# A change to a kernel

A Trainium2 kernel in raw Bass. Each change is traced through the code before it is run; then its result is given, and at the end why.

## The inputs

From the reference program:

~~~python
D_MODEL = 1024
BATCH = 1
SEQ = 128
DEPTH = 2
DEC_BATCH = 1
DEC_SEQ = 512
PAST_LEN = 128
GRID_W = 64
H_A = 4
Q_RANK = 192
KV_RANK = 128
NOPE_A = 64
ROPE_A = 32
V_A = 64
H_B = 4
P_B = 64
G_B = 2
N_B = 64
D_CONV = 5
SSD_CHUNK = 128
D_B = H_B * P_B
CONV_CH = D_B + 2 * G_B * N_B
H_C = 4
K_C = 64
V_C = 64
HGRN_CHUNK = 16
D_C = H_C * V_C
H_D = 4
KV_D = 2
G_D = H_D // KV_D
HD_D = 64
WINDOW = 128
ATTN_BLOCK = 128
ROPE_BASE = 10000.0
D_MIX = H_A * V_A + D_B + D_C + H_D * HD_D
D_FF = 2816
N_SUB = 3
ALPHA = (2 * DEPTH) ** 0.25
BETA = (8 * DEPTH) ** -0.25
EPS = 1e-6
F_MIN = 1e-6
IN_SIZES = (Q_RANK, KV_RANK, ROPE_A,
            D_B, CONV_CH, 2 * H_B,
            H_C * K_C, 2 * H_C * K_C, D_C, D_C,
            H_D * HD_D, KV_D * HD_D, KV_D * HD_D)
D_IN = sum(IN_SIZES)
IN_SPLITS = tuple(int(v) for v in np.cumsum(IN_SIZES)[:-1])
F32 = jnp.float32
NEG = -1e30
kernel_name = 'hybrid_diffusion_prefix_trunk_step'
~~~

The reference program's inputs, by name, type and shape:

~~~text
x_prompt: float32 [1, 128, 1024]
x_sample: float32 [1, 512, 1024]
cache_a_ckv: float32 [1, 2, 128, 128]
cache_a_krope: float32 [1, 2, 128, 32]
state_b_ssm: float32 [1, 2, 2, 4, 64, 64]
state_c_hgrn: float32 [1, 2, 2, 4, 64, 64]
cache_d_k: float32 [1, 2, 128, 2, 64]
cache_d_v: float32 [1, 2, 128, 2, 64]
c: float32 [1, 1024]
c_ctx: float32 [1024]
w_mod: float32 [2, 1024, 9216]
b_mod: float32 [2, 9216]
ln_g: float32 [2, 3, 1024]
ln_b: float32 [2, 3, 1024]
ffn_w_gu: float32 [2, 2, 1024, 5632]
ffn_w_down: float32 [2, 2, 2816, 1024]
w_in: float32 [2, 1024, 2920]
w_out: float32 [2, 1024, 1024]
mla_q_norm: float32 [2, 192]
mla_kv_norm: float32 [2, 128]
mla_w_uq: float32 [2, 192, 384]
mla_w_ukv: float32 [2, 128, 512]
ssd_conv_w: float32 [2, 5, 512]
ssd_conv_b: float32 [2, 512]
ssd_a_log: float32 [2, 2, 4]
ssd_dt_bias: float32 [2, 2, 4]
ssd_d: float32 [2, 2, 4]
ssd_norm: float32 [2, 256]
hgrn_lb_logits: float32 [2, 2, 256]
hgrn_norm: float32 [2, 256]
gqa_sink: float32 [2, 4]
~~~

## The kernel

This version passes the check below. Parts that the changes do not touch are left out, as marked.

~~~python
from contextlib import ExitStack
import numpy as np
import concourse.bass as bass
from concourse import mybir
from concourse.alu_op_type import AluOpType as ALU
F32 = mybir.dt.float32
F32R = mybir.dt.float32r
I32 = mybir.dt.int32
ACT = mybir.ActivationFunctionType
AX_X = mybir.AxisListType.X
P = 128
D_MODEL, DEPTH, LAT, CTX, PAST = 1024, 2, 512, 128, 128
TOK = LAT + CTX
EXT = TOK + PAST
KT_M = D_MODEL // P
# ... lines 16 to 28 left out
LEVELS = 7
SLOT = 8 * 512
SEGS = ((0, 0, LAT), (2, LAT, CTX))
C_CQ, C_CKV, C_Z, C_BC, C_DT = 0, 192, 352, 864, 1120
C_CQH, C_FB, C_G, C_DQ, C_DK = 1128, 1640, 2152, 2408, 2664
R_BMOD, R_LNG, R_LNB = 0, 72, 96
R_QN, R_KVN, R_CW, R_CB, R_SN, R_HN = 0, 2, 3, 33, 39, 41
ROWS1, ROWS2 = 120, 43
FG = FT // 2
GROUP_JOBS = FG + KT_M
FFN_JOBS = 2 * GROUP_JOBS
# ... lines 40 to 46 stand in the diff
    def put(name, a):
        nonlocal width
        b = np.zeros((P, a.shape[1]), np.float32)
        b[:a.shape[0]] = a
        parts.append(b)
        at[name] = (width, a.shape[1])
# ... lines 53 to 55 left out
    def rope(dim):
# ... lines 57 to 60 left out
        for a, pos in enumerate((row, col)):
# ... lines 62 to 70 left out
    put("ones", np.ones((P, P)))
    put("block", (i[:, None] // 64 == i[None, :] // 64).astype(np.float32))
    cos, sin, swap = rope(ROPE)
    ca, sa, pa = np.ones((QK_A, LAT)), np.zeros((QK_A, LAT)), np.zeros((QK_A, QK_A))
# ... lines 75 to 83 left out
    for d in range(2):
        for ct in range(2):
            for p in range(P):
                sel[d * 4 + ct * 2 + p // 64, d * 2 + ct, p] = 1
    put("sel", sel.reshape(8, 4 * P))
    masks = [np.eye(P)]
    for lev in range(1, LEVELS + 1):
        m = 2 ** (lev - 1)
# ... lines 92 to 96 left out
def plan_layer():
    fills = [(f"mod{i}", 1) for i in range(MOD_NORM)] + [("zx", 1), ("bc", 8)]
    fills += [(f"mod{i}", 1) for i in range(MOD_NORM, MOD_FILLS)]
    fills += [("g", 1), ("qf", 1), ("fi", 1), ("a", 1), ("d", 5), ("o0", 1), ("o1", 1)]
    number, total, loaded = {}, [0, 0], []
    for n, (name, k) in enumerate(fills):
        number[name] = n
# ... lines 104 to 110 stand in the diff
    units = []
    for kind in "AD":
        for t in (0, 1, 2, 3, None):
            for h in range(4):
                if t is None:
                    units.append(dict(kind=kind, h=h, q=LAT, lo=4, hi=5, cache=False, t=None, tiles=[4]))
                    continue
                lo, hi = (0, 4) if kind == "A" else (max(t - 1, 0), min(t + 2, 4))
                units.append(dict(kind=kind, h=h, q=t * P, lo=lo, hi=hi, cache=True, t=t,
                                  tiles=list(range(lo, hi)) + [5]))
    return number, loaded, job, units
def trunk_kernel(nc, a, consts, const_at):
    number, loaded_at, job, units = plan_layer()
    with ExitStack() as ctx:
# ... lines 125 to 128 left out
        banks = ctx.enter_context(nc.psum_tensor("banks", [P, 8, 512], F32))
# ... lines 130 to 137 left out
        MOD = sb("mod", 144)[:].rearrange("p (s w m g) -> p s w m g", s=3, w=3, m=8)
# ... lines 139 to 153 left out
        with ExitStack() as mixers:
            def msb(name, cols):
                return mixers.enter_context(nc.sbuf_tensor(name, [P, cols], F32))
            H = msb("h_mod", KT_M * TOK)[:].rearrange("p (k t) -> p k t", k=KT_M)
            mixed = msb("mixed", KT_M * TOK)
            MIX = mixed[:].rearrange("p (k t) -> p k t", k=KT_M)
# ... lines 160 to 176 left out
        GATE, SQX = view(2 * FG * TOK + 2 * RAW, 2, TOK), view(0, KT_M, TOK)
        Q, KF, KB, PF, SE, SI, PB = (view(i * 1280, 2, TOK) for i in range(7))
# ... lines 179 to 207 left out
        ident, ones, block1 = cc("ident"), cc("ones"), cc("block")
# ... lines 209 to 236 left out
        def w_slot(name, k, c):
            return W[:, number[name] % 2, 0:k * c].rearrange("p (k c) -> p k c", k=k)
        def chain(eng, signal):
            count = [0]
            def link(ins):
                count[0] += 1
                ins.then_inc(signal, 1)
                eng.wait_ge(signal, count[0])
# ... lines 245 to 251 left out
        def _(sp):
# ... lines 253 to 261 left out
            with sp.Fori(0, DEPTH) as l:
# ... lines 263 to 303 left out
                for d in range(2):
                    for ct in range(2):
                        at = (d * 2 + ct) * P
                        sp.dma_start(S0B[:, at:at + P].rearrange("p (h n) -> p h n", h=2),
                                     a["state_b_ssm"][0, l, d, 2 * ct:2 * ct + 2].rearrange("h p n -> p h n")).then_inc(small, 16)
                        at //= 2
                        sp.dma_start(S0C[:, at:at + 64],
                                     a["state_c_hgrn"][0, l, d, 2 * ct:2 * ct + 2].rearrange("h k v -> (h k) v")).then_inc(small, 16)
# ... lines 312 to 341 left out
                sp.wait_ge(s["w_used"], MOD_FIRST - 1)
# ... lines 343 to 393 left out
                sp.sem_inc(go, 1)
# ... lines 395 to 400 left out
        def _(pe):
            mm = nc.tensor.matmul
# ... lines 403 to 414 left out
            with pe.Fori(0, DEPTH) as l:
# ... lines 416 to 418 left out
                def weights(name):
                    pe.wait_ge(w_loaded[number[name] % 2], loaded_at[number[name]])
# ... lines 421 to 431 left out
                def used():
                    pe.wait_ge(s["done"], dense_count[0])
                    pe.sem_inc(s["w_used"], 1)
                def side(name, w, c0, m):
                    k = SIDE.index(name)
                    if k:
                        pe.wait_ge(s["side_freed"], k)
                    if name == "vd":
                        for c in range(NCH):
                            ins = product(banks[:, 6 + c // 4, (c % 4) * P:(c % 4) * P + P],
                                          [(H[:, k, c * P:(c + 1) * P], w[:, k, c0:c0 + m]) for k in range(8)])
                    else:
                        for b, t0, n in SEGS:
                            ins = product(banks[0:m, 6 + b // 2, 0:n], [(w[:, k, c0:c0 + m], H[:, k, t0:t0 + n]) for k in range(8)])
                    ins.then_inc(s["side_done"], 1)
                def side_used(name):
                    pe.wait_ge(s["side_done"], SIDE.index(name) + 1)
                    pe.sem_inc(s["w_used"], 1)
                dense_count = [0]
                def run(name, *args):
                    dense(name, *args)
                    dense_count[0] = job[name] + 1
                def mod_fill(i, bank=6):
                    weights(f"mod{i}")
                    w = w_slot(f"mod{i}", 8, 512)
                    product(banks[0:2, bank, :], [(SC[:, k, :], w[:, k, :]) for k in range(8)]).then_inc(s["mod_row"], 1)
                    pe.wait_ge(s["mod_row"], i + 1)
                    pe.sem_inc(s["w_used"], 1)
                    pe.wait_ge(s["mrow_copied"], i + 1)
                    if i == MOD_FIRST:
                        pe.wait_ge(s["centred"], 4)
                    for m in range(4):
                        at = 256 + (4 * i + m) * 2
                        ins = nc.tensor.transpose(banks[:, 7, at:at + 2], MROW[:, m * P:(m + 1) * P], ident[0:2, 0:2])
                    ins.then_inc(s["mod_turned"], 1)
# ... lines 467 to 473 left out
                def ffn(sub):
                    def split_product(b0, par, c0, width, hi, lo, kt, last_hidden=0):
# ... lines 476 to 480 left out
                        for i, (hf, k) in enumerate(order):
# ... lines 482 to 484 left out
                            for w, x in ((wlo, hi), (whi, lo), (whi, hi)):
                                ins = mm(banks[:, b0 + hf, 0:HALF], w[:, k, :], x[:, k, t], start=w is wlo and k == 0,
                                         stop=w is whi and x is hi and k == kt - 1, skip_group_check=True)
# ... lines 488 to 492 left out
                    def first_gate_up(par):
                        whi, wlo = (x[par].rearrange("p (w k c) -> p w k c", w=2, k=KT_M) for x in (WHI, WLO))
                        for k in range(KT_M):
                            pe.wait_ge(s["h_lo"], 8 * (sub // 2) + k + 1)
                            for g in range(2):
                                for hf in range(2):
                                    t = slice(hf * HALF, (hf + 1) * HALF)
                                    out = banks[:, 4 * par + 2 * g + hf, 0:HALF]
                                    mm(out, wlo[:, g, k], HHI[:, k, t], start=k == 0, stop=False, skip_group_check=True)
                                    mm(out, whi[:, g, k], HLO[:, k, t], start=False, stop=False, skip_group_check=True)
                                    ins = mm(out, whi[:, g, k], HHI[:, k, t], start=False, stop=k == KT_M - 1, skip_group_check=True)
# ... lines 504 to 530 left out
                    mean_product(sub)
                def mean_product(sub):
                    pe.wait_ge(s["x_summed"], KT_M * (sub + 1))
                    for b, t0, n in SEGS:
                        ins = mm(banks[:, 6 + b // 2, 0:n], ones, GATE[:, 0, t0:t0 + n], start=True, stop=True)
                    ins.then_inc(s["mean_ready"], 1)
# ... lines 537 to 545 stand in the diff
                ffn(0)
                layer_norm(0)
                weights("zx")
                w = w_slot("zx", 8, 512)
                for k in range(KT_M):
                    pe.wait_ge(s["modded"], 8 + k + 1)
                    for ct in range(2):
                        for b, t0, n in SEGS:
                            ins = mm(banks[:, slot(job[f"x{ct}"]) + b, 0:n], w[:, k, 256 + ct * P:256 + (ct + 1) * P],
                                     H[:, k, t0:t0 + n], start=k == 0, stop=k == KT_M - 1, skip_group_check=True)
                        if k == KT_M - 1:
                            ins.then_inc(s["done"], 1)
                run("dt", W_DT, 0, 8, H, 8)
                weights("bc")
                w2 = w_slot("bc", 8, 512)
                for g, name in enumerate(("b0", "b1", "c0", "c1")):
                    run(name, w2, g * P, P, H, 8)
                def spread(d):
                    j = job[f"sel{d}"]
                    slot_free(j)
                    mm(banks[:, slot(j), :], sel[:, d, :], DT_B[:, 0, 0:LAT], start=True, stop=True)
                    mm(banks[:, slot(j) + 1, :], sel[:, d, :], DT_B[:, 1, 0:LAT], start=True, stop=True)
                    mm(banks[:, slot(j) + 2, 0:P], sel[:, d, :], DT_B[:, 0, LAT:TOK], start=True, stop=True)
                    mm(banks[:, slot(j) + 2, P:2 * P], sel[:, d, :], DT_B[:, 1, LAT:TOK], start=True, stop=True).then_inc(s["done"], 1)
                run("z0", w, 0, P, H, 8)
                pe.wait_ge(s["bc_ready"], 2)
                for c in range(NCH):
                    if c >= 2:
                        pe.wait_ge(s["v_ready"], c - 1)
                    for ct in range(2):
                        ins = nc.tensor.transpose(banks[:, 6 + c % 2, ct * P:(ct + 1) * P], XT[:, ct, c * P:(c + 1) * P], ident)
# ... lines 577 to 579 left out
                spread(1)
                run("z1", w, P, P, H, 8)
                used()
                pe.sem_inc(s["w_used"], 1)
                spread(2)
                spread(3)
# ... lines 586 to 592 stand in the diff
                        if lev == 0:
                            pe.wait_ge(s["level_k"], mx + 1)
                            q, k = Q, KL
                        else:
                            pe.wait_ge(s["prods"], 3 * (LEVELS * mx + lev))
                            q, k = QL, KL
                        for c in range(NCH):
                            n = (mx * (LEVELS + 1) + lev) * NCH + c
                            if n - mx * (LEVELS + 1) * NCH >= 3:
                                pe.wait_ge(s["att_used"], n - 2)
                            for h in (0, 2, 1, 3):
                                rows = slice(64 * (h % 2), 64 * (h % 2) + 64)
                                cols = slice(c * P, (c + 1) * P)
                                ins = mm(banks[:, 2 * (n % 3) + h % 2, (h // 2) * P:(h // 2 + 1) * P], k[rows, h // 2, cols],
# ... lines 607 to 629 stand in the diff
                        if c >= 4:
                            pe.wait_ge(s["k_copied"], NCH * mx + c - 3)
                        for d in range(4):
# ... lines 633 to 645 stand in the diff
                            pe.wait_ge(s["cs_used"], 4 * mx + t - 1)
                        for d in range(4):
                            c = 4 if t == 3 else (t, 3 - t)[d // 2]
                            ct = d % 2
# ... lines 650 to 657 stand in the diff
                        ins.then_inc(s["ft_turned"], 1)
                    pe.wait_ge(s["sin_ready"], mx + 1)
                    j = job[f"y{mx}"]
                    b0 = slot(j)
                    for ct in range(2):
                        for c in range(NCH):
                            out = banks[:, b0 + ct, c * P:(c + 1) * P] if c < 4 else banks[:, b0 + 2, ct * P:(ct + 1) * P]
                            for hh in range(2):
                                h = 2 * ct + hh
                                ins = mm(out[64 * hh:64 * hh + 64], V[:, c, h * 64:(h + 1) * 64], ATT[:, c, 2 * hh + ct, :],
                                         start=True, stop=c == 4, skip_group_check=True)
                            if c < 4:
                                cols = slice(c * P, (c + 1) * P)
                                mm(out, SIN[:, c, ct, :], PF[:, ct, cols], start=False, stop=False, skip_group_check=True)
                                ins = mm(out, SIN[:, c, 2 + ct, :], SI[:, ct, cols], start=False, stop=True, skip_group_check=True)
                    ins.then_inc(s["done"], 1)
                    if mx == 0:
                        side("hq1", w_slot("qf", 8, 512), P, P)
                        pe.wait_ge(s["ft_ready"], 1)
                    pe.wait_ge(s["ysq"], mx + 1)
                    j = job[f"ms{mx}"]
                    slot_free(j)
                    for ct in range(2):
                        mm(banks[:, slot(j) + ct, :], block1, SQ[:, ct, 0:LAT], start=True, stop=True)
                        ins = mm(banks[:, slot(j) + 2, ct * P:(ct + 1) * P], block1, SQ[:, ct, LAT:TOK], start=True, stop=True)
# ... lines 683 to 689 stand in the diff
                w = w_slot("fi", 8, 512)
                run("f2", w, 0, P, H, 8)
                run("f3", w, P, P, H, 8)
                j = job["iv"]
                slot_free(j)
                for c in range(NCH):
                    out = banks[:, slot(j) + c // 2, (c % 2) * 256:(c % 2) * 256 + 256]
                    ins = product(out, [(H[:, k, c * P:(c + 1) * P], w[:, k, 256:512]) for k in range(8)])
# ... lines 698 to 704 left out
                for b, t0, n in SEGS:
                    mm(banks[:, slot(j) + b, 0:n], ones, SQA[:, 0, t0:t0 + n], start=True, stop=False)
                    ins = mm(banks[:, slot(j) + b, 0:n], ones[0:64, :], SQA[0:64, 1, t0:t0 + n], start=False, stop=True)
                ins.then_inc(s["done"], 1)
                side("vd", w_slot("d", 8, 512), 3 * P, P)
                side_used("vd")
# ... lines 711 to 713 left out
                for b, t0, n in SEGS:
                    ins = mm(banks[:, slot(j) + b, 0:n], ones, SQA[:, 0, t0:t0 + n], start=True, stop=True)
                ins.then_inc(s["done"], 1)
                pe.wait_ge(s["side_freed"], len(SIDE))
# ... lines 718 to 722 left out
                def rotate(n):
# ... lines 724 to 729 left out
                    mm(banks[0:rows, 6, :], (cc("swap_a", QK_A) if rows == QK_A else cc("swap_d")), ap, start=True, stop=True).then_inc(s["rot_done"], 1)
                for h in range(4):
# ... lines 732 to 734 left out
                    for b, t0, n in SEGS:
                        out = banks[0:QK_A, slot(j) + b, 0:n]
                        mm(out, W_UQ[:, 0, cols], CQN[:, 0, t0:t0 + n], start=True, stop=False)
                        ins = mm(out, W_UQ[0:64, 1, cols], CQN[0:64, 1, t0:t0 + n], start=False, stop=True)
# ... lines 739 to 741 left out
                for h in range(4):
# ... lines 743 to 745 left out
                    mm(banks[0:NOPE, slot(j), :], wk, CKN[:, 0:LAT], start=True, stop=True)
                    mm(banks[0:NOPE, slot(j) + 2, 0:256], wk, CKN[:, LAT:EXT], start=True, stop=True).then_inc(s["done"], 1)
# ... lines 748 to 795 left out
                for u in range(len(units) + 4):
                    if u < len(units):
# ... lines 798 to 802 left out
                        for i in range(len(un["tiles"])):
# ... lines 804 to 812 left out
                             for t in un["tiles"]]
                        product(banks[:, 6 + g % 2, h * 64:(h + 1) * 64],
                                [(PTS[:, u % 2, i * P:(i + 1) * P], vt) for i, vt in enumerate(v)]).then_inc(s["pv_done"], 1)
# ... lines 816 to 833 left out
                pe.sem_inc(arrived, 1)
# ... lines 835 to 852 left out
        def _(act):
            def f(out, in_, func=ACT.Copy, **kw):
                return nc.scalar.activation(out, in_, func, **kw)
            act.wait_ge(init_lb, 1)
            f(LBT[:, 0:8], LBT[:, 0:8], ACT.Exp).then_inc(init_lb, 1)
            f(SC, LBT[:, 8:24].rearrange("p (g k) -> p k g", g=2), ACT.Silu).then_inc(init_cond, 1)
            with act.Fori(0, DEPTH) as l:
                link = chain(act, s["act_chain"])
                def finish(ins, signal, value):
                    ins.then_inc(signal, 1)
                    act.wait_ge(signal, value)
# ... lines 864 to 872 left out
                def mod_row(i, bank=6):
                    act.wait_ge(s["mod_row"], i + 1)
                    if i:
                        act.wait_ge(s["mod_turned"], i)
                    f(MROW, banks[0:2, bank, :]).then_inc(s["mrow_copied"], 1)
# ... lines 878 to 882 left out
                def modulate(sub):
                    act.wait_ge(s["mod_ready"], 1 + (sub == 2))
                    for m in range(KT_M):
# ... lines 886 to 891 left out
                        for g, (b, t0, n) in enumerate(SEGS):
                            ins = f(dst[:, t0:t0 + n], X[:, m, t0:t0 + n], ACT.Identity,
                                    scale=MOD[:, sub, 1, m, g:g + 1], bias=MOD[:, sub, 0, m, g:g + 1])
# ... lines 895 to 900 left out
                def ffn(sub):
                    def gate(par, c, n, hid, dst, split_next):
                        act.wait_ge(s["f_done"], n + 1)
                        act.wait_ge(s["hid_lo"], hid)
                        f(GATE[:, c], banks[:, 4 * par:4 * par + 2, 0:HALF], ACT.Silu).then_inc(s["gated"], 1)
# ... lines 906 to 923 left out
                def layer_norm(sub, meanwhile=None):
                    for i in range(4):
                        act.wait_ge(s["centred"], 4 * sub + i + 1)
                        f(SQX[:, 2 * i:2 * i + 2, :], X[:, 2 * i:2 * i + 2, :], ACT.Square).then_inc(s["squared"], 1)
# ... lines 928 to 938 left out
                act.wait_ge(s["w_used"], MOD_FIRST)
# ... lines 940 to 948 left out
                def conv_silu(i):
                    act.wait_ge(s["conv_out"], i + 1)
                    bias = PT2[:, R_CB + i:R_CB + i + 1]
                    f(conv_dst[i][:, 0:LAT], CONV[:, 0:LAT], ACT.Silu, bias=bias)
                    finish(f(conv_dst[i][:, LAT:TOK], CONV[:, LAT + 4:644], ACT.Silu, bias=bias), s["bc_ready"], i + 1)
                r, e, w1, lg = (DTW[:, k, :] for k in range(4))
                for i, name in enumerate(conv_jobs):
# ... lines 956 to 960 left out
                    finish(f(CPAD[:, i % 2, 6 + LAT:6 + TOK], group_cols(j, 2, CTX)), s["conv_in"], i + 1)
                    act.sem_inc(freed[j % 2], 1)
                    if i >= 1:
                        conv_silu(i - 1)
                    if i == 2:
                        act.wait_ge(s["dt_step"], 2)
                        link(f(e, r, ACT.Abs))
                        finish(f(e, e, ACT.Exp, scale=-1.0), s["dt_step"], 3)
                    if i == 3:
                        act.wait_ge(s["dt_step"], 4)
                        finish(f(lg, w1, ACT.Ln), s["dt_step"], 5)
                conv_silu(5)
                evacuate("z0", both("z0", ZS[:, 0]), ACT.Silu)
                for c in range(NCH):
                    act.wait_ge(s["xt_turned"], c + 1)
                    finish(f(V[:, c, :], banks[:, 6 + c % 2, 0:256]), s["v_ready"], c + 1)
                for d in range(4):
                    j = job[f"sel{d}"]
                    act.wait_ge(s["done"], j + 1)
                    dst = (PF, SI)[d // 2][:, d % 2]
                    f(dst[:, 0:LAT], banks[:, slot(j) + 1, :])
                    finish(f(dst[:, LAT:TOK], banks[:, slot(j) + 2, P:2 * P]), s["adt_copied"], d + 1)
                    if d == 1:
                        evacuate("z1", both("z1", ZS[:, 1]), ACT.Silu)
                act.sem_inc(s["gla_act"], 1)
                def side_out(name, dst, func=ACT.Copy, rows=P):
                    act.wait_ge(s["side_done"], SIDE.index(name) + 1)
                    if name == "vd":
                        f(VD_LAT, banks[:, 6, :].rearrange("p (c n) -> p c n", n=P))
                        ins = f(VD_CTX, banks[:, 7, 0:P])
                    else:
                        for b, t0, n in SEGS:
                            ins = f(dst[:, t0:t0 + n], banks[0:rows, 6 + b // 2, 0:n], func)
                    ins.then_inc(s["side_freed"], 1)
                side1 = (("cq0", CQ[:, 0]), ("cq1", CQ[0:64, 1], ACT.Copy, 64), ("ckv", KVR), ("kr", KR[0:QK_A], ACT.Copy, QK_A),
                         ("qd0", QD[:, 0]), ("qd1", QD[:, 1]), ("kd", KD))
                def gla(mx):
                    act.wait_ge(s["excl_zero"], mx + 1)
                    for lev in range(1, LEVELS + 1):
                        m = 2 ** (lev - 1)
                        act.wait_ge(s["att_done"], (mx * (LEVELS + 1) + lev) * NCH)
                        if lev > 1:
                            act.wait_ge(s["sums"], 4 * (LEVELS * mx + lev - 1))
                        (q1, q2), (k1, k2) = halves(QL, m), halves(KL, m)
                        for dst, src in ((q1, halves(SI, m)[0]), (q2, halves(PF, m)[1]),
# ... lines 1006 to 1013 stand in the diff
                    act.wait_ge(s["sums"], 4 * LEVELS * (mx + 1))
                    ends = lambda ap, i: ap.rearrange("p k (c i) -> p k c i", i=P)[:, :, :, i]
                    link(f(DEC[:, 0], ends(PF, P - 1), ACT.Exp))
                    link(f(DEC[:, 1], ends(SI, 0), ACT.Exp))
# ... lines 1018 to 1032 stand in the diff
                        act.wait_ge(s["side_freed"], len(SIDE) - 1)
                        f(SQA[:, 0], CQ[:, 0], ACT.Square).then_inc(s["aq_sq"], 1)
                        f(SQA[0:64, 1], CQ[0:64, 1], ACT.Square).then_inc(s["aq_sq"], 1)
                    act.wait_ge(s["y_ready"], mx + 1)
                    f(SQ, Y, ACT.Square).then_inc(s["ysq"], 1)
                    if mx == 0:
                        side_out("hq1", Q[:, 1])
                    j = job[f"ms{mx}"]
                    act.wait_ge(s["done"], j + 1)
                    b0 = slot(j)
                    link(f(RB[:, :, 0:LAT], banks[:, b0:b0 + 2, :], ACT.Ln, scale=1.0 / 64, bias=eps))
                    link(f(RB[:, :, LAT:TOK], banks[:, b0 + 2, 0:256].rearrange("p (k n) -> p k n", k=2), ACT.Ln, scale=1.0 / 64, bias=eps))
                    act.sem_inc(freed[j % 2], 1)
# ... lines 1046 to 1052 stand in the diff
                        f((PF, SI)[i // 2][:, i % 2, t0:t0 + n], group_cols(j, b, n), ACT.Sigmoid)
                        ins = f((KF, KB)[i // 2][:, i % 2, t0:t0 + n], group_cols(j, b, n), ACT.Sigmoid, scale=-1.0)
                    finish(ins, s["f_raw"], i + 1)
                    act.sem_inc(freed[j % 2], 1)
                j = job["iv"]
                b0 = slot(j)
                pair = lambda ap: ap.rearrange("p (c n) -> p c n", n=256)
                evacuate("iv", [(pair(banks[:, b0, :]), V[:, 0:2, :]), (pair(banks[:, b0 + 1, :]), V[:, 2:4, :]),
                                (banks[:, b0 + 2, 0:256], V[:, 4, :])])
                act.wait_ge(s["f_ready"], 4)
                link(f(PF, PF, ACT.Ln))
                link(f(SI, SI, ACT.Ln))
                act.sem_inc(s["gla_act"], 1)
                gla(1)
                for n, (name, size) in enumerate((("msq", Q_RANK), ("mskv", KV_RANK))):
# ... lines 1068 to 1073 left out
                    for b, t0, k in SEGS:
                        link(f(RA[:, t0:t0 + k], group_cols(j, b, k), ACT.Ln, scale=1.0 / size, bias=eps))
                    act.sem_inc(freed[j % 2], 1)
                    finish(f(RA, RA, ACT.Exp, scale=-0.5), s["aq_rstd"], n + 1)
                    if n == 0:
                        side_out("vd", None)
# ... lines 1080 to 1083 left out
                finish(f(KD[:, TOK:EXT], banks[:, 7, 2 * P:3 * P]), s["cache_ready"], 1)
# ... lines 1085 to 1093 left out
                act.sem_inc(s["attn_in_act"], 1)
                act.wait_ge(s["new_turned"], 1)
                finish(f(NEWROWS[:, 0:2 * P + QK_A], banks[:, 7, 0:2 * P + QK_A]), s["new_ready"], 1)
# ... lines 1097 to 1099 left out
                def probs(u):
                    un = units[u]
                    n = len(un["tiles"]) * P
# ... lines 1103 to 1109 left out
                    f(PRB[:, u % 2, 0:n], src, ACT.Exp, scale=scale_of(un), bias=sc[:, 1:2], accum_out=sc[:, 2:3]).then_inc(s["expd"], 1)
# ... lines 1111 to 1114 left out
                    n = len(un["tiles"]) * P
# ... lines 1116 to 1123 left out
                act.sem_inc(arrived, 1)
                act.wait_ge(go, l + 1)
        @blockctx.vector
        def _(dve):
# ... lines 1128 to 1141 left out
            v.tensor_tensor(LBW[:], LBT[:, 0:4], LBT[:, 4:8], ALU.add).then_inc(init_lb, 1)
# ... lines 1143 to 1145 left out
            v.tensor_tensor(LBN[:], LBT[:, 4:8], LBW[:], ALU.mult).then_inc(init_lb, 1)
            v.memset(LB[:], 0.0).then_inc(init_lb, 1)
            dve.wait_ge(init_lb, 6)
            with dve.Fori(0, DEPTH) as l:
                link = chain(dve, s["dve_chain"])
                def finish(ins, signal, value):
                    ins.then_inc(signal, 1)
                    dve.wait_ge(signal, value)
# ... lines 1154 to 1164 left out
                def modulation(r0, r1, turned):
                    dve.wait_ge(s["mod_turned"], turned)
                    rows = MOD.rearrange("p s w m g -> p (s w m) g")[:, r0:r1]
                    link(v.tensor_tensor(rows, banks[:, 7, 256 + 2 * r0:256 + 2 * r1].rearrange("p (r g) -> p r g", g=2),
                                         bc(PT1[:, r0:r1].unsqueeze(2), [P, r1 - r0, 2]), ALU.add))
# ... lines 1170 to 1173 left out
                dve.sem_inc(s["mod_ready"], 1)
# ... lines 1175 to 1180 left out
                def scale_residual(sub):
                    dve.wait_ge(s["modded"], 8 * (sub + 1))
                    link(v.tensor_scalar(X, X, float(ALPHA), None, ALU.mult))
                def add_up(sub, m):
                    if m == 0:
                        dve.sem_inc(s["x_summed"], 1)
                    else:
                        finish(v.tensor_tensor(GATE[:, 0], X[:, 0] if m == 1 else GATE[:, 0], X[:, m], ALU.add), s["x_summed"], KT_M * sub + m + 1)
                def residual(name, sub, m):
                    j = job[name]
                    dve.wait_ge(s["done"], j + 1)
                    for g, (b, t0, n) in enumerate(SEGS):
                        ins = v.scalar_tensor_tensor(out=X[:, m, t0:t0 + n], in0=group_cols(j, b, n), scalar=MOD[:, sub, 2, m, g:g + 1],
                                                     in1=X[:, m, t0:t0 + n], op0=ALU.mult, op1=ALU.add)
# ... lines 1195 to 1197 left out
                def ffn(sub):
                    def hidden(par, c, hid, hi, lo, split_next):
                        dve.wait_ge(s["gated"], hid + 1)
                        v.tensor_tensor(GATE[:, c].rearrange("p (h t) -> p h t", h=2), GATE[:, c].rearrange("p (h t) -> p h t", h=2),
                                        banks[:, 4 * par + 2:4 * par + 4, 0:HALF], ALU.mult).then_inc(s["product"], 1)
                        dve.wait_ge(s["product"], hid + 1)
                        dve.sem_inc(f_freed[par], 1)
# ... lines 1205 to 1207 left out
                    for g in range(2):
# ... lines 1209 to 1218 left out
                        for m in range(KT_M):
# ... lines 1220 to 1224 left out
                            for src, t0, cols, grp in ((banks[:, b, 0:HALF], 0, HALF, 0), (banks[:, b + 1, 0:LAT - HALF], HALF, LAT - HALF, 0),
                                                       (banks[:, b + 1, LAT - HALF:HALF], LAT, CTX, 1)):
                                ins = v.scalar_tensor_tensor(out=X[:, m, t0:t0 + cols], in0=src, scalar=MOD[:, sub, 2, m, grp:grp + 1],
                                                             in1=X[:, m, t0:t0 + cols], op0=ALU.mult, op1=ALU.add)
# ... lines 1229 to 1232 left out
                def layer_norm(sub, meanwhile=None):
                    dve.wait_ge(s["mean_ready"], sub + 1)
                    for i in range(4):
                        for b, t0, n in SEGS:
                            x2 = X[:, 2 * i:2 * i + 2, t0:t0 + n]
                            ins = v.scalar_tensor_tensor(out=x2, in0=bc(banks[:, 6 + b // 2, 0:n].unsqueeze(1), [P, 2, n]),
                                                         scalar=-1.0 / D_MODEL, in1=x2, op0=ALU.mult, op1=ALU.add)
# ... lines 1240 to 1249 stand in the diff
                    dve.wait_ge(s["centred"], 4 * sub + 4)
                    for m in range(KT_M):
                        link(v.tensor_tensor(X[:, m, :], X[:, m, :], RS[:], ALU.mult))
                        v.tensor_scalar(X[:, m, :], X[:, m, :], PT1[:, R_LNG + 8 * sub + m:R_LNG + 8 * sub + m + 1],
                                        PT1[:, R_LNB + 8 * sub + m:R_LNB + 8 * sub + m + 1], ALU.mult, ALU.add).then_inc(s["affine"], 1)
# ... lines 1255 to 1269 left out
                for i in range(6):
# ... lines 1271 to 1273 left out
                    for tap in range(TAPS):
                        src = CPAD[:, i % 2, tap:tap + 644]
                        wt = PT2[:, R_CW + 6 * tap + i:R_CW + 6 * tap + i + 1]
                        if tap == 0:
                            link(v.tensor_scalar(CONV, src, wt, None, ALU.mult))
                        else:
                            ins = v.scalar_tensor_tensor(out=CONV, in0=src, scalar=wt, in1=CONV, op0=ALU.mult, op1=ALU.add)
                            if tap < TAPS - 1:
                                link(ins)
                            else:
                                finish(ins, s["conv_out"], i + 1)
                    if i == 1:
                        j = job["dt"]
                        dve.wait_ge(s["done"], j + 1)
                        for b, t0, n in SEGS:
                            link(v.tensor_scalar(r[:, t0:t0 + n], group_cols(j, b, n, 8), DTP[:, 0:1], None, ALU.add))
                        dve.sem_inc(freed[j % 2], 1)
                        dve.sem_inc(s["dt_step"], 1)
                    if i == 2:
                        dve.wait_ge(s["dt_step"], 3)
                        finish(v.tensor_scalar(w1, e, 1.0, None, ALU.add), s["dt_step"], 4)
                    if i == 3:
                        dve.wait_ge(s["dt_step"], 5)
                        t2 = DT_B[:, 0]
                        link(v.tensor_scalar(t2, w1, -1.0, None, ALU.add))
                        link(v.tensor_tensor(e, e, t2, ALU.subtract))
                        link(v.reciprocal(w1, w1))
                        link(v.tensor_tensor(e, e, w1, ALU.mult))
                        link(v.tensor_tensor(lg, lg, e, ALU.add))
                        link(v.scalar_tensor_tensor(out=DT_B[:, 0], in0=r, scalar=0.0, in1=lg, op0=ALU.max, op1=ALU.add))
                        finish(v.tensor_scalar(DT_B[:, 1], DT_B[:, 0], DTP[:, 3:4], None, ALU.mult), s["dt_ready"], 1)
                dve.wait_ge(s["bc_ready"], 6)
                for d in range(4):
                    j = job[f"sel{d}"]
                    dve.wait_ge(s["adt_copied"], d + 1)
                    ct = d % 2
                    for b, t0, n in SEGS:
                        ins = v.tensor_tensor((KF, KB)[d // 2][:, ct, t0:t0 + n], group_cols(j, b, n), BB[:, ct, t0:t0 + n], ALU.mult)
# ... lines 1312 to 1318 stand in the diff
                    def merge(lev):
                        mask = bc(masks[:, lev, :].unsqueeze(1).unsqueeze(1), [P, 2, 2, P])
                        for c in range(NCH):
                            n = (mx * (LEVELS + 1) + lev) * NCH + c
                            dve.wait_ge(s["att_done"], n + 1)
                            v.copy_predicated(ATT[:, c].rearrange("p (a b) n -> p a b n", a=2), mask,
                                              banks[:, 2 * (n % 3):2 * (n % 3) + 2, 0:256].rearrange("p a (b n) -> p a b n", b=2)).then_inc(s["att_used"], 1)
                    merge(0)
                    for lev in range(1, LEVELS + 1):
                        m = 2 ** (lev - 1)
                        at = LEVELS * mx + lev
                        dve.wait_ge(s["exps"], 4 * at)
                        v.tensor_tensor(QL, QL, Q, ALU.mult).then_inc(s["prods"], 1)
# ... lines 1332 to 1343 stand in the diff
                    for x, y in ((KF, SE), (KB, PB)):
                        v.tensor_tensor(x, x, y, ALU.mult).then_inc(s["fin_prod"], 1)
                    dve.wait_ge(s["sin_zero"], mx + 1)
                    if mx == 0:
                        dve.wait_ge(s["s0_turned"], 1)
                        src = banks[:, 6, 0:256].rearrange("p (d n) -> p d n", d=4)
# ... lines 1350 to 1355 left out
                    dve.sem_inc(s["s0_ready"], 1)
                    for t in range(4):
                        dve.wait_ge(s["cs_done"], 4 * mx + t + 1)
                        cs = banks[:, 4 + t % 2, :].rearrange("p (d n) -> p d n", d=4)
                        for hh in range(2):
                            rows = slice(64 * hh, 64 * hh + 64)
                            if t == 3:
                                link(v.tensor_copy(FIN[rows, :].rearrange("p (d n) -> p d n", d=4), cs[rows, :, rows]))
                                continue
                            for d in range(4):
                                src_c, dst_c = (t, t + 1) if d < 2 else (3 - t, 2 - t)
                                link(v.scalar_tensor_tensor(out=SIN[rows, dst_c, d, rows], in0=SIN[rows, src_c, d, rows],
                                                            scalar=DEC[rows, d // 2, d % 2, src_c:src_c + 1], in1=cs[rows, d, rows],
                                                            op0=ALU.mult, op1=ALU.add))
                        dve.sem_inc(s["cs_used"], 1)
                    dve.sem_inc(s["fin_out"], 1)
                    dve.sem_inc(s["sin_ready"], 1)
# ... lines 1373 to 1376 left out
                    for src, cols in parts:
                        if mx == 1:
                            link(v.tensor_copy(Y[:, :, cols], src))
                        else:
                            for ct in range(2):
                                link(v.scalar_tensor_tensor(out=Y[:, ct, cols], in0=XT[:, ct, cols], scalar=DS[:, ct:ct + 1],
                                                            in1=src[:, ct], op0=ALU.mult, op1=ALU.add))
                    dve.sem_inc(freed[j % 2], 1)
                    if mx == 0:
                        link(v.tensor_tensor(Y, Y, ZS, ALU.mult))
                    dve.sem_inc(s["y_ready"], 1)
                    dve.wait_ge(s["y_rstd"], mx + 1)
                    g0 = (R_SN, R_HN)[mx]
                    for ct in range(2):
                        dst = MIX[:, 2 + ct] if mx == 0 else Y[:, ct]
                        link(v.scalar_tensor_tensor(out=dst, in0=Y[:, ct], scalar=PT2[:, g0 + ct:g0 + ct + 1], in1=RB[:, ct],
                                                    op0=ALU.mult, op1=ALU.mult))
                    if mx == 1:
                        link(v.tensor_tensor(MIX[:, 4:6], Y, MIX[:, 4:6], ALU.mult))
                    dve.sem_inc(s["mixed_ready"], 1)
                gla(0)
                for i in range(4):
                    dve.wait_ge(s["f_raw"], i + 1)
                    d, ct = i // 2, i % 2
# ... lines 1401 to 1407 left out
                for ct, rows in ((0, P), (1, 64)):
                    v.scalar_tensor_tensor(out=CQN[0:rows, ct], in0=CQ[0:rows, ct], scalar=PT2[0:rows, R_QN + ct:R_QN + ct + 1],
                                           in1=RA[0:rows], op0=ALU.mult, op1=ALU.mult).then_inc(s["aq_norm"], 1)
                dve.wait_ge(s["aq_rstd"], 2)
                v.scalar_tensor_tensor(out=CKN[:, 0:TOK], in0=KVR, scalar=PT2[:, R_KVN:R_KVN + 1], in1=RA,
                                       op0=ALU.mult, op1=ALU.mult).then_inc(s["akv_norm"], 1)
# ... lines 1414 to 1422 left out
                    n = len(un["tiles"]) * P
# ... lines 1424 to 1432 left out
                for u in range(len(units) + 4):
# ... lines 1434 to 1439 left out
                    if u % 4 == 1:
# ... lines 1441 to 1446 left out
                        v.tensor_tensor(ON[:, g % 2].rearrange("p (h n) -> p h n", h=4),
                                        banks[:, 6 + g % 2, 0:256].rearrange("p (h n) -> p h n", h=4),
                                        bc(sc[:, 5].unsqueeze(2), [P, 4, 64]), ALU.mult).then_inc(s["on_ready"], 1)
# ... lines 1450 to 1462 left out
                dve.sem_inc(arrived, 1)
# ... lines 1464 to 1469 left out
        def _(pool):
# ... lines 1471 to 1473 left out
            with pool.Fori(0, DEPTH) as l:
# ... lines 1475 to 1478 left out
                pool.sem_inc(s["pads"], 1)
                sums_done = [0]
                for mx in range(2):
# ... lines 1482 to 1484 left out
                    pool.sem_inc(s["sin_zero"], 1)
# ... lines 1486 to 1489 left out
                    pool.sem_inc(s["excl_zero"], 1)
                    for lev in range(1, LEVELS + 1):
                        m = 2 ** (lev - 1)
                        nb = 2 * TOK // (2 * m)
                        pool.wait_ge(s["exps"], 4 * (LEVELS * mx + lev))
# ... lines 1495 to 1501 left out
                pool.sem_inc(arrived, 1)
# ... lines 1503 to 1526 left out
~~~

## The check

Each version is built for the chip and then run in the instruction-level simulator with its race detector on. The run must end, and the outputs must be finite and agree with the reference within bounds. A version can fail by a data race, a semaphore race, a deadlock, NaN or inf, wrong values, a read of memory that it has not written, or a refusal by the build. The simulator fills memory that was never written with NaN and refuses most reads of bytes that still belong to an earlier tile.

## Change 1, to the kernel above

~~~diff
--- before.py
+++ after.py
@@ -40,7 +40,7 @@
 HALF = TOK // 2
 RAW = 2 * KT_M * P
 MOD_FILLS, MOD_FIRST, MOD_NORM = 18, 10, 12
-SIDE = ("g0", "g1", "hq0", "hq1", "cq0", "cq1", "ckv", "kr", "qd0", "qd1", "kd", "vd")
+SIDE = ("g0", "g1", "hq0", "f0", "hq1", "cq0", "cq1", "ckv", "kr", "qd0", "qd1", "kd", "vd")
 N_SMALL = 46
 def constants():
     parts, at, width = [], {}, 0
@@ -104,7 +104,7 @@
         total[n % 2] += 16 * k
         loaded.append(total[n % 2])
     jobs = ["x0", "x1", "dt", "b0", "b1", "c0", "c1", "z0", "sel0", "sel1", "z1", "sel2", "sel3", "y0", "ms0"]
-    jobs += ["f0", "f1", "f2", "f3", "iv", "y1", "ms1"]
+    jobs += ["f1", "f2", "f3", "iv", "y1", "ms1"]
     jobs += ["msq", "mskv"] + [f"q{h}" for h in range(4)] + [f"k{h}" for h in range(4)] + ["va"]
     jobs += [f"o{m}" for m in range(KT_M)]
     job = {n: i for i, n in enumerate(jobs)}
@@ -537,9 +537,11 @@
                 def layer_norm(sub):
                     if sub == 0:
                         mod_fill(MOD_FIRST, 2)
-                    pe.wait_ge(s["sq_summed"], sub + 1)
-                    for b, t0, n in SEGS:
-                        ins = mm(banks[:, 4 + b // 2, 0:n], ones, SQX[:, 0, t0:t0 + n], start=True, stop=True)
+                    tiles = (0, 2, 4, 6) if sub == 0 else (0,)
+                    for i, k in enumerate(tiles):
+                        pe.wait_ge(s["sq_summed"], i + 1 if sub == 0 else 4 + sub)
+                        for b, t0, n in SEGS:
+                            ins = mm(banks[:, 4 + b // 2, 0:n], ones, SQX[:, k, t0:t0 + n], start=i == 0, stop=i == len(tiles) - 1, skip_group_check=True)
                     ins.then_inc(s["var_ready"], 1)
                     if sub == 0:
                         mod_fill(MOD_FIRST + 1, 2)
@@ -586,7 +588,7 @@
                 def gla(mx):
                     pe.wait_ge(s["gla_act"], mx + 1)
                     if mx == 1:
-                        pe.wait_ge(s["side_freed"], 4)
+                        pe.wait_ge(s["side_freed"], SIDE.index("hq1") + 1)
                     for p in range(2):
                         pe.wait_ge(freed[p], len([j for j in range(job[f"y{mx}"]) if j % 2 == p]))
                     for lev in range(LEVELS + 1):
@@ -607,23 +609,27 @@
                                          q[rows, h // 2, cols], start=True, stop=True)
                             ins.then_inc(s["att_done"], 1)
                         if mx == 0:
-                            if 0 < lev < LEVELS:
-                                mod_fill(MOD_NORM + lev - 1)
+                            if lev < MOD_FILLS - MOD_NORM:
+                                mod_fill(MOD_NORM + lev)
+                            else:
+                                if lev == MOD_FILLS - MOD_NORM:
+                                    pe.wait_ge(s["mod_ready"], 2)
+                                    weights("g")
+                                ct = lev - (MOD_FILLS - MOD_NORM)
+                                side(f"g{ct}", w_slot("g", 8, 256), ct * P, P)
                         else:
                             if lev in (0, 4):
                                 weights("a" if lev < 4 else "d")
                             if lev == LEVELS - 1:
                                 continue
-                            name = SIDE[4 + min(lev, LEVELS - 1)]
+                            name = SIDE[SIDE.index("cq0") + min(lev, LEVELS - 1)]
                             c0, m = {"cq0": (0, P), "cq1": (P, 64), "ckv": (C_CKV, P), "kr": (256, QK_A),
                                      "qd0": (0, P), "qd1": (P, P), "kd": (2 * P, P)}[name]
                             side(name, w_slot("a", 8, 352) if lev < 4 else w_slot("d", 8, 512), c0, m)
                             if lev == 3:
                                 side_used(name)
                     if mx == 0:
-                        pe.wait_ge(s["mod_ready"], 2)
-                        weights("g")
-                        side("g0", w_slot("g", 8, 256), 0, P)
+                        side_used("g1")
                     pe.wait_ge(s["fin_prod"], 4 * (mx + 1))
                     pe.wait_ge(s["att_used"], (mx + 1) * (LEVELS + 1) * NCH)
                     for c in range(NCH):
@@ -633,13 +639,13 @@
                             ins = nc.tensor.transpose(banks[:, c % 4, d * P:(d + 1) * P], (KF, KB)[d // 2][:, d % 2, c * P:(c + 1) * P], ident)
                         ins.then_inc(s["k_turned"], 1)
                     if mx == 0:
-                        pe.wait_ge(s["side_freed"], 1)
+                        pe.wait_ge(s["side_freed"], 2)
                         for d in range(4):
                             ins = nc.tensor.transpose(banks[:, 6, d * 64:(d + 1) * 64], S0B[:, d * P:(d + 1) * P], ident[0:64, 0:64])
                         ins.then_inc(s["s0_turned"], 1)
                         pe.wait_ge(s["s0_ready"], 1)
-                        side("g1", w_slot("g", 8, 256), P, P)
-                        side_used("g1")
+                        weights("qf")
+                        side("hq0", w_slot("qf", 8, 512), 0, P)
                     pe.wait_ge(s["k_copied"], NCH * (mx + 1))
                     for t in range(4):
                         if t >= 2:
@@ -650,8 +656,7 @@
                             ins = mm(banks[:, 4 + t % 2, d * P:(d + 1) * P], KTOK[:, c, d, :], V[:, c, ct * P:(ct + 1) * P], start=True, stop=True)
                         ins.then_inc(s["cs_done"], 1)
                     if mx == 0:
-                        weights("qf")
-                        side("hq0", w_slot("qf", 8, 512), 0, P)
+                        side("f0", w_slot("qf", 8, 512), 2 * P, P)
                         pe.wait_ge(s["fin_out"], 1)
                         for d in range(4):
                             ins = nc.tensor.transpose(banks[0:64, slot(job["ms0"]), d * P:(d + 1) * P], FIN[:, d * 64:(d + 1) * 64], ident)
@@ -683,7 +688,6 @@
                     ins.then_inc(s["done"], 1)
                 gla(0)
                 w = w_slot("qf", 8, 512)
-                run("f0", w, 2 * P, P, H, 8)
                 run("f1", w, 3 * P, P, H, 8)
                 used()
                 weights("fi")
@@ -1006,8 +1010,10 @@
                                          (k1, halves(SE, m)[0]), (k2, halves(PB, m)[1])):
                             f(dst, src, ACT.Exp).then_inc(s["exps"], 1)
                         if mx == 0:
-                            if lev > 1:
-                                mod_row(MOD_NORM + lev - 2)
+                            if lev <= MOD_FILLS - MOD_NORM:
+                                mod_row(MOD_NORM + lev - 1)
+                            else:
+                                side_out("g0", MIX[:, 4], ACT.Silu)
                         else:
                             if lev < LEVELS:
                                 side_out(*side1[lev - 1])
@@ -1018,15 +1024,15 @@
                     for ap in (PF, SI, SE, PB):
                         f(ap, ap, ACT.Exp).then_inc(s["fin_exp"], 1)
                     if mx == 0:
-                        side_out("g0", MIX[:, 4], ACT.Silu)
+                        side_out("g1", MIX[:, 5], ACT.Silu)
                     else:
                         side_out(*side1[LEVELS - 1])
                     for c in range(NCH):
                         act.wait_ge(s["k_turned"], NCH * mx + c + 1)
                         f(KTOK[:, c], banks[:, c % 4, :].rearrange("p (d n) -> p d n", d=4)).then_inc(s["k_copied"], 1)
                     if mx == 0:
-                        side_out("g1", MIX[:, 5], ACT.Silu)
                         side_out("hq0", Q[:, 0])
+                        side_out("f0", MIX[:, 0])
                         act.wait_ge(s["ft_turned"], 1)
                         f(FINT[:], banks[0:64, slot(job["ms0"]), :]).then_inc(s["ft_ready"], 1)
                     else:
@@ -1046,7 +1052,10 @@
                     f(RB, RB, ACT.Exp, scale=-0.5).then_inc(s["y_rstd"], 1)
                 gla(0)
                 act.wait_ge(s["mixed_ready"], 1)
-                for i in range(4):
+                act.wait_ge(s["side_freed"], SIDE.index("f0") + 1)
+                f(PF[:, 0], MIX[:, 0], ACT.Sigmoid)
+                finish(f(KF[:, 0], MIX[:, 0], ACT.Sigmoid, scale=-1.0), s["f_raw"], 1)
+                for i in range(1, 4):
                     j = job[f"f{i}"]
                     act.wait_ge(s["done"], j + 1)
                     for b, t0, n in SEGS:
@@ -1240,10 +1249,15 @@
                         ins.then_inc(s["centred"], 1)
                     for i in range(4):
                         dve.wait_ge(s["squared"], 4 * sub + i + 1)
-                        link(v.tensor_tensor(SQX[:, 2 * i], SQX[:, 2 * i], SQX[:, 2 * i + 1], ALU.add))
+                        ins = v.tensor_tensor(SQX[:, 2 * i], SQX[:, 2 * i], SQX[:, 2 * i + 1], ALU.add)
+                        if sub == 0:
+                            ins.then_inc(s["sq_summed"], 1)
+                            continue
+                        link(ins)
                         if i:
                             link(v.tensor_tensor(SQX[:, 0], SQX[:, 0], SQX[:, 2 * i], ALU.add))
-                    dve.sem_inc(s["sq_summed"], 1)
+                    if sub:
+                        dve.sem_inc(s["sq_summed"], 1)
                     if meanwhile:
                         meanwhile()
                     dve.wait_ge(s["rstd"], sub + 1)
@@ -1312,7 +1326,7 @@
                     ins.then_inc(freed[j % 2], 1)
                 def gla(mx):
                     if mx == 1:
-                        dve.wait_ge(s["side_freed"], 4)
+                        dve.wait_ge(s["side_freed"], SIDE.index("hq1") + 1)
                     for p in range(2):
                         dve.wait_ge(freed[p], len([j for j in range(job[f"y{mx}"]) if j % 2 == p]))
                     finish(v.tensor_tensor(KL, KF, KB, ALU.add), s["level_k"], mx + 1)
@@ -1332,12 +1346,12 @@
                         (k1, k2) = halves(KL, m)
                         v.tensor_tensor(k1, k1, halves(KF, m)[0], ALU.mult).then_inc(s["prods"], 1)
                         v.tensor_tensor(k2, k2, halves(KB, m)[1], ALU.mult).then_inc(s["prods"], 1)
+                        if mx == 0 and lev == MOD_FILLS - MOD_NORM:
+                            modulation(4 * MOD_FIRST, 72, MOD_FILLS)
+                            link(v.tensor_scalar(MOD[:, 2, 1], MOD[:, 2, 1], 1.0, None, ALU.add))
+                            link(v.tensor_scalar(MOD[:, 2, 2], MOD[:, 2, 2], 0.5, None, ALU.mult))
+                            dve.sem_inc(s["mod_ready"], 1)
                         merge(lev)
-                    if mx == 0:
-                        modulation(4 * MOD_FIRST, 72, MOD_FILLS)
-                        link(v.tensor_scalar(MOD[:, 2, 1], MOD[:, 2, 1], 1.0, None, ALU.add))
-                        link(v.tensor_scalar(MOD[:, 2, 2], MOD[:, 2, 2], 0.5, None, ALU.mult))
-                        dve.sem_inc(s["mod_ready"], 1)
                     dve.wait_ge(s["fin_exp"], 4 * mx + 4)
                     for x, y in ((PF, Q), (SI, Q)):
                         v.tensor_tensor(x, x, y, ALU.mult).then_inc(s["fin_prod"], 1)
~~~

### Trace

1. Hunks in order.
- `SIDE` gains "f0" at index 3.
- `jobs` loses "f0", so every job from f1 on drops by one and changes parity.
- PE `layer_norm`: sub 0 accumulates SQX tiles 0, 2, 4, 6 into banks 4 and 5.
- PE `gla`: the `side_freed` constant becomes an index. Mod fills 12..17 move to levels 0..5, and g0, g1 to levels 6, 7.
- PE tail: hq0 goes before the `cs` products and f0 after them. `run("f0")` is gone.
- ACT `gla`: mod_row starts at level 1, g0 is copied out at level 7, g1 after the final exps, and f0 to `MIX[:, 0]`.
- ACT: sigmoids of f0 read `MIX[:, 0]`.
- DVE `layer_norm`: `sq_summed` rises four times in sub 0.
- DVE `gla`: the wait becomes an index, and the modulation moves into level 6 before `merge`.

2. `sq_summed` totals. Sub 0: DVE's four pair sums carry `then_inc`, giving 1..4, and PE waits for i+1 = 1, 2, 3, 4. Sub 1: one `sem_inc` gives 5, and PE waits for 4+1. Sub 2: 6 against 4+2. Counts match.

3. Is SQX stable while PE reads it? In sub 0, `continue` skips the add into SQX[:, 0], so tile 2i is written once and then read. DVE drops its `link`, but its next pair uses other tiles. PE's last matmul posts `var_ready`, ahead of `rstd`.

4. Accumulation in banks 4 and 5. SEGS has b=0 (512 columns, bank 4) and b=2 (128 columns, bank 5). Each bank gets start at i=0 and stop at i=3, one group per bank. The Trainium skill's PSUM page says `first_mm` clears the bits of a whole bank in the quadrants written; no other group is open in either bank. The first matmul now runs earlier. PE has already passed `centred` 4 inside `mod_fill(MOD_FIRST, 2)`, which follows DVE's residual reads in DVE order. Closed. The sum equals the old one up to rounding.

5. Mod fills at level 0. PE has waited for `gla_act` 1, which ACT raises after finishing V's copies out of banks 6 and 7. `mod_fill(12)` writes bank 6, then waits for `mrow_copied` 13. ACT level 1 waits for `att_done` 5, which PE has posted, issues its exps, then runs `mod_row(12)`, which needs `mod_row` 13 and `mod_turned` 12. Both are available.
Middle trip, PE level 3: fill 15, with ACT at level 4 doing mod_row(15).
Last, PE level 5: fill 17, with ACT level 6 mod_row(17) after `att_done` 30. ACT's `sums` 20 depends on exps already issued. No cycle.

6. DVE at level 6. After the products come `modulation(40, 72, 18)` and then `merge(6)`. `mod_turned` 18 comes from PE level 5, which needs only earlier merges. PE level 6 needs `prods` 18, raised before the modulation, and for later tiles `att_used` from merge(6). PE only then waits for `mod_ready` 2. No cycle. DVE reads bank 7 columns 336..399, and PE writes bank 7 again for g0 only after `mod_ready` 2, a `sem_inc` behind linked operations. Level 6 attention uses banks 0..5. Collision closed.

7. Does early MOD data disturb a reader? Rows 40..71 are sub 1's gate and all of sub 2. The printed `modulate(2)` waits for `mod_ready` 2, and sub 1's other rows, 24..39, are untouched.

8. g0 and g1. Level 6: g0 has k=0 and no wait, and bank 6 was released by `mrow_copied` 18. ACT level 7 waits for `att_done` 35, levels 0..6, does the exps, and copies g0 once `side_done` is 1. PE level 7 waits for `prods` 21, which needs those exps, then g1 waits for `side_freed` 1. ACT copies g1 after its final exps, giving `side_freed` 2, before any `k_turned` wait. PE's S0B transposes into bank 6 wait for exactly 2.

9. Weight slots. Fill numbers: mod12..17 are 14..19, g is 20, qf is 21, fi is 22. Before level 0, zx and bc are released. After fill 17 `w_used` is 20, and `side_used("g1")` gives 21. qf uses slot 1, last held by mod17, so it can load before g is released. fi uses slot 0, g's slot, released after `side_done` 2. qf itself is released after f1's `done`; f0, hq0 and hq1 precede f1 on PE, and matmuls complete in order by the Trainium skill's TensorE page. SP's loading lines are left out.

10. hq0 placed earlier. PE has waited for `s0_ready` 1, so DVE has finished bank 6, and hq0 needs `side_freed` 2. ACT copies it to Q[:, 0] after `side_done` 3. Are Q's readers finished? PE passed `fin_prod` 4, all four final products, and its own lev 0 reads precede. Safe.

11. f0. PE waits for `side_freed` 3, and ACT raises that after the KTOK copies without waiting on `cs`. ACT copies f0 into `MIX[:, 0]`, raising `side_freed` to 4, then waits for `ft_turned`. PE's transposes need `fin_out`, which DVE reaches from `cs_done`. hq1 waits for 4 and leaves 5. No deadlock. The `cs` banks are 4 and 5, apart from 6 and 7.

12. Reading f0 back. ACT waits for `mixed_ready` 1 and `side_freed` 4, then reads MIX[:, 0], full TOK width, both segments written. Increment 5 cannot precede 4, because PE gates hq1 on 4. `f_raw` reaches 1 with the second sigmoid behind the first on strict FIFO ACT. PF and KF had their last PE readers before `done` for y0, which `mixed_ready` follows. DVE output uses MIX[:, 2:4], and the gate uses 4 and 5. Whether another view aliases row 0 of `mixed` is in lines 179 to 207, left out.

13. Parity. y0 stays 13 and ms0 14. Now f1=15, f2=16, f3=17, iv=18, y1=19, ms1=20. y1 takes the same parity as y0, and ms1 that of ms0, the arrangement gla(0) already has. Before y1 PE has waited for `k_copied` 10 and `sin_ready` 2, so k banks 0..3 and cs banks 4..5 are read. Printed frees are computed by `len([...])`. DVE and ACT address by `slot(j)`. The f0 job loses both its producer and its free, so the counts agree. Attention's own waits are not printed.

14. gla(1) sides. Start waits are index 4 + 1 = 5 on PE and DVE. Level 0 takes SIDE[5] cq0, level 3 kr at 8, level 5 qd1, level 6 is skipped, and level 7 takes SIDE[11] kd. ACT's `len(SIDE) - 1` = 12 covers all but vd, and PE's later wait is 13. All consistent with `side1`.

15. Weighing. No printed line gives a fault. The riskiest new access is the staging of f0 in `MIX[:, 0]`; its write-to-read order is closed by `act.wait_ge(s["side_freed"], SIDE.index("f0") + 1)`, while aliasing rests on lines left out. The parity flip in the unprinted attention code is the second risk. The version is expected to pass.

Verdict before the run: it passes the check (chance of passing: 77 in 100).

### Result

The version passed the check.

## Why change 1 passed

A near version failed with a data race:

~~~text
PsumBankConflict: PSUM bank conflict (core 0): DVE READ(banks) and the earlier PE WRITE(banks) both use PSUM bank 7, partitions 0-31, and nothing orders them: the earlier instruction is PE instruction #3792 and engine DVE is only synchronized with PE instructions through #3783.
Prior Instruction I-3885 :  PE Matmult out=[dt.float32@banks_set+3584:[[4096, 128], [1, 128]]] in=[dt.float32@h_mod_set+512:[[5120, 128], [1, 128]], dt.float32@w_slots_set+128:[[8192, 128], [1, 128]]] start_tensor_calc=True stop_tensor_calc=False tile_size=(128, 128) tile_position=(0, 0) 
[cut]
~~~

From that version to this one:

~~~diff
--- before.py
+++ after.py
@@ -613,5 +613,7 @@
                                 mod_fill(MOD_NORM + lev)
                             else:
-                                weights("g")
+                                if lev == MOD_FILLS - MOD_NORM:
+                                    pe.wait_ge(s["mod_ready"], 2)
+                                    weights("g")
                                 ct = lev - (MOD_FILLS - MOD_NORM)
                                 side(f"g{ct}", w_slot("g", 8, 256), ct * P, P)
@@ -1345,10 +1347,10 @@
                         v.tensor_tensor(k1, k1, halves(KF, m)[0], ALU.mult).then_inc(s["prods"], 1)
                         v.tensor_tensor(k2, k2, halves(KB, m)[1], ALU.mult).then_inc(s["prods"], 1)
+                        if mx == 0 and lev == MOD_FILLS - MOD_NORM:
+                            modulation(4 * MOD_FIRST, 72, MOD_FILLS)
+                            link(v.tensor_scalar(MOD[:, 2, 1], MOD[:, 2, 1], 1.0, None, ALU.add))
+                            link(v.tensor_scalar(MOD[:, 2, 2], MOD[:, 2, 2], 0.5, None, ALU.mult))
+                            dve.sem_inc(s["mod_ready"], 1)
                         merge(lev)
-                    if mx == 0:
-                        modulation(4 * MOD_FIRST, 72, MOD_FILLS)
-                        link(v.tensor_scalar(MOD[:, 2, 1], MOD[:, 2, 1], 1.0, None, ALU.add))
-                        link(v.tensor_scalar(MOD[:, 2, 2], MOD[:, 2, 2], 0.5, None, ALU.mult))
-                        dve.sem_inc(s["mod_ready"], 1)
                     dve.wait_ge(s["fin_exp"], 4 * mx + 4)
                     for x, y in ((PF, Q), (SI, Q)):
~~~

The easiest place to break was PSUM bank 7. Each `mod_fill` transposes into `banks[:, 7, at:at + 2]`. DVE's `modulation(4 * MOD_FIRST, 72, MOD_FILLS)` then reads columns 336..399 of that bank. The g sides, now at levels 6 and 7, write their context segment to `banks[0:m, 6 + b // 2, 0:n]`, also bank 7. The columns differ, but the PSUM page and the message both judge by bank and quadrant.

What holds is `pe.wait_ge(s["mod_ready"], 2)` before `weights("g")` at level 6. DVE raises that count after the linked modulation. The read must also come before `merge(7)`, and here it stands ahead of `merge(6)`: left after the level loop, it would sit behind `merge(7)`, which needs level 7 attention from a PE still waiting, and both would stop (not run).

The near version had neither. Its message names a PE write at `banks_set+3584` = 7 × 512, with weights at `w_slots_set+128`: the k = 0 context matmul of g1. The DVE read is likely the late modulation; the message prints only `DVE READ(banks)`. DVE was synchronized only through #3783, and the write is #3792. The kernel before the change had the same wait ahead of g0, after all levels.

On a chip. No chip run of this version is shown, and a pass in the simulator leaves that open.

The trace in hindsight. The forecast was right. Step 6 decided it: it named the bank 7 read of columns 336..399, the `mod_ready` 2 wait ahead of g0, and the absence of a cycle with `merge(6)`. The level counts recount as written: `att_done` 5, 30 and 35, `prods` 18 and 21, `w_used` 20 then 21, SIDE[5] to SIDE[11]. The last step ranked f0's staging in `MIX[:, 0]` and the parity flip as riskiest, while the near version's failure lay in step 6's place. Steps 9, 12 and 13 rested partly on left-out lines (SP's loads, views of `mixed`, attention waits). The pass settles those doubts for the simulator only.

To carry over. When matmuls move earlier into a PSUM bank that another engine still reads, check that a wait orders them after that read whatever the columns, and that the reader reaches its signal without needing work queued behind that wait.
